# A change to a kernel

A Trainium2 kernel in Tile. Each change is traced through the code before it is run; then its result is given, and at the end why.

## The inputs

From the reference program:

~~~python
D_MODEL = 1024
BATCH = 1
SEQ = 512
DEPTH = 2
MIX_WIDTH = D_MODEL
PLE_DIM = 256
QBLOCK = 128
EPS = 1e-6
W_A = MIX_WIDTH // 4
POOL_WINDOWS = (2, 4, 8, 16)
N_POOL_GROUPS = 4
POOL_GC = W_A // N_POOL_GROUPS
W_B = MIX_WIDTH - W_A
DV_B = 128
H_B = W_B // DV_B
DK_B = DV_B // 2
B_ROT = DK_B // 4
ROPE_THETA = 500000.0
W_C = MIX_WIDTH // 2
DV_C = 128
H_C = W_C // DV_C
D_NOPE = 128
D_ROPE = 64
DQK_C = D_NOPE + D_ROPE
Q_LORA = 256
KV_LORA = 128
MLA_THETA = 10000.0
W_D = MIX_WIDTH - W_C
DK_D = 128
DV_D = 128
H_D = W_D // DV_D
CONV_K = 4
CHUNK = 64
CONV_CH = H_D * (2 * DK_D + DV_D)
EVEN_WIDTHS = (W_A, W_A, 2 * H_B * DK_B, 2 * H_B * DK_B, H_B * DV_B, W_B)
ODD_WIDTHS = (Q_LORA, KV_LORA, D_ROPE, W_C, CONV_CH, H_D, H_D, W_D)
N_MIXERS = 2
N_META = 16
BLOCK = 128
NEG_INF = -1e30
FOX_HEADS = 16
FOX_HEAD_DIM = D_MODEL // FOX_HEADS
FOX_IN = 3 * D_MODEL + FOX_HEADS
FOX_FORGET_BIAS = 2.0
HG_HEADS = 8
HG_KEY_DIM = 128
HG_VAL_DIM = D_MODEL // HG_HEADS
TOP_K = 2
def setup_inputs(seed=0):
    out = dict(first_inputs(seed))
    for name, value in second_inputs(seed + 1).items():
        if name != "x":
            out[name + "_2"] = value
    return out
def setup_inputs(seed=0):
    import zlib
    import numpy as np
    out = dict(_drawn_inputs(seed))
    spreads = {}
    factors = {'ev_pool_scale': 7.374,
     'ev_q_norm': 5.483,
     'ev_k_norm': 5.06,
     'ev_subln': 4.211,
     'od_q_a_norm': 8.0,
     'od_kv_a_norm': 8.0,
     'od_q_norm': 8.0,
     'od_k_norm': 8.0,
     'od_a_log': 2.766,
     'od_o_norm': 7.001,
     'meta_tokens_2': 3.446,
     'fox_norm_2': 6.846,
     'fox_b_f_2': 4.09,
     'fox_q_norm_2': 6.543,
     'fox_k_norm_2': 8.0,
     'hg_norm_2': 5.93,
     'hg_b_f_2': 29.049,
     'hg_lb_logits_2': 4.099,
     'hg_o_norm_2': 8.0,
     'moe_norm_2': 3.715,
     'moe_b_grp_2': 8.0,
     'moe_b_rt_2': 5.928}
    for name, (base, spread) in spreads.items():
        noise = np.random.default_rng([zlib.crc32(name.encode()), seed]).standard_normal(out[name].shape)
        drawn = base * np.exp(spread * noise) if base else spread * noise
        out[name] = jnp.asarray(drawn.astype(out[name].dtype))
    for name, factor in factors.items():
        out[name] = (out[name] * factor).astype(out[name].dtype)
    return out
~~~

## The kernel

This version passes the check below. Parts that the changes do not touch are left out, as marked.

~~~python
import math
from contextlib import ExitStack, contextmanager
import numpy as np
import concourse.bass as bass
import concourse.tile as tile
from concourse import mybir
from concourse._compat import with_exitstack
F32 = mybir.dt.float32
F32R = mybir.dt.float32r
BF = mybir.dt.bfloat16
I32 = mybir.dt.int32
AF = mybir.ActivationFunctionType
ALU = mybir.AluOpType
AX = mybir.AxisListType
PSUM = bass.MemoryType.PSUM
EPS = 1e-6
NEG = -1.0e30
P = 128
D = 1024
def bc(ap, shape):
    return ap.to_broadcast(shape)
class Kern:
    def __init__(self, ctx, tc, A, out):
        self.ctx, self.tc, self.nc, self.A, self.out = ctx, tc, tc.nc, A, out
# ... lines 25 to 31 stand in the diff
    def pool(self, name, bufs=1, **kw):
        return self.tc.tile_pool(name=name, bufs=bufs, reuse_waits="tile", **kw)
    def consts(self):
        nc, c = self.nc, self.const
        with self.pool("ctmp", 1) as t, self.pool("cps", 2, space=PSUM) as ps:
            io = t.tile([P, P], F32, name="io")
            nc.gpsimd.iota(io, pattern=[[1, P]], base=0, channel_multiplier=-1, allow_small_or_imprecise_dtypes=True)
            self.ident = c.tile([P, P], F32, name="ident")
            nc.vector.tensor_scalar(self.ident, io, 0.0, None, op0=ALU.is_equal)
            self.identb = c.tile([P, P], BF, name="identb")
            nc.vector.tensor_copy(self.identb, self.ident)
            self.maskU = c.tile([P, P], BF, name="maskU")
# ... lines 44 to 94 left out
        nc, A = self.nc, self.A
# ... lines 96 to 148 left out
    def rstd(self, pool, ss, n, name, eps=EPS):
# ... lines 150 to 155 left out
        for _ in range(3):
# ... lines 157 to 163 left out
    def split(self, hi, lo, src, hi_eng="act", lo_eng="pool"):
# ... lines 165 to 174 left out
        at = 0
# ... lines 176 to 181 left out
        per = min(nk, self.wcols // nw)
        sub = max(1, 1024 // nw)
        for k0 in range(0, nk, per):
# ... lines 185 to 196 left out
    def proj_tm(self, xh, xl, toks, W, n0, nw, evac, K=D, tile_outer=False):
        nc = self.nc
        nk = K // P
        def step(o, k, wh, wl, t0, tw):
            nc.tensor.matmul(o, xh[:, k, t0:t0 + tw], wh, start=(k == 0), stop=False)
            nc.tensor.matmul(o, xh[:, k, t0:t0 + tw], wl, start=False, stop=False)
            nc.tensor.matmul(o, xl[:, k, t0:t0 + tw], wh, start=False, stop=(k == nk - 1))
        if tile_outer:
            ws = list(self.w_stream(W, K, n0, nw))
            for i, (t0, tw) in enumerate(toks):
                ps = self.psmm.tile([P, 512], F32, name="mm")
                for k, wh, wl in ws:
                    step(ps[:tw, :nw], k, wh, wl, t0, tw)
                evac(i, ps[:tw, :nw])
            return
        ps = [self.psmm.tile([P, 512], F32, name="mm") for _ in toks]
        for k, wh, wl in self.w_stream(W, K, n0, nw):
            for i, (t0, tw) in enumerate(toks):
                step(ps[i][:tw, :nw], k, wh, wl, t0, tw)
        for i, (t0, tw) in enumerate(toks):
            evac(i, ps[i][:tw, :nw])
    def proj_fm(self, xh, xl, cuts, W, n0, nw, evac, K=D):
        nc = self.nc
        nk = K // P
        fs = [(f, min(P, nw - f)) for f in range(0, nw, P)]
        if not isinstance(cuts[0], list):
            cuts = [cuts] * len(fs)
        ps = [[self.psmm.tile([P, 512], F32, name="mm") for _ in cuts[a]] for a in range(len(fs))]
        for k, wh, wl in self.w_stream(W, K, n0, nw):
            for a, (f, fw) in enumerate(fs):
                for b, (t0, tw) in enumerate(cuts[a]):
                    o = ps[a][b][:fw, :tw]
                    nc.tensor.matmul(o, wh[:, f:f + fw], xh[:, k, t0:t0 + tw], start=(k == 0), stop=False)
                    nc.tensor.matmul(o, wh[:, f:f + fw], xl[:, k, t0:t0 + tw], start=False, stop=False)
                    nc.tensor.matmul(o, wl[:, f:f + fw], xh[:, k, t0:t0 + tw], start=False, stop=(k == nk - 1))
        for a, (f, fw) in enumerate(fs):
            for b, (t0, tw) in enumerate(cuts[a]):
                evac(a, b, ps[a][b][:fw, :tw])
    def to_fm(self, pool, src, nk, gain, xh, xl, tag, meta=None, kout=0, pst=None):
# ... lines 236 to 240 left out
            pt = pst.tile([P, 512], F32, name="tp")
# ... lines 242 to 246 left out
            pm = pst.tile([P, 512], F32, name="tp")
# ... lines 248 to 252 left out
    def evac_split(self, ps, hi, lo, g=None):
        nc = self.nc
        if g is None:
            nc.scalar.activation(hi, ps, AF.Copy)
            nc.vector.tensor_sub(lo, ps, hi.bitcast(F32))
        else:
            nc.scalar.activation(hi, ps, AF.Copy, scale=g)
            nc.vector.scalar_tensor_tensor(lo, ps, g, hi.bitcast(F32), op0=ALU.mult, op1=ALU.subtract)
    def norm_fm(self, pool, gname, xh, xl, tag, meta=False):
        nc = self.nc
        ss = pool.tile([P, 5], F32, name=tag + "ss")
# ... lines 264 to 345 left out
        cc, s2, half = self.rope[which]
# ... lines 347 to 353 left out
    def attn_scores_exp(self, pool, mms, n, tag, sums, bufs=3):
# ... lines 355 to 359 left out
        nm = pool.tile([P, 1], F32, name=tag + "nm", bufs=4)
# ... lines 361 to 365 left out
        nc, A, tc = self.nc, self.A, self.tc
        W = A["ev_w_in"][0]
        toks = [(i * P, P) for i in range(4)]
# ... lines 369 to 378 left out
            xh = xp.tile([P, 8, 512], F32R, name="xh")
            xl = xp.tile([P, 8, 512], F32R, name="xl")
# ... lines 381 to 401 left out
            og = sc.tile([P, 4, 6, 128], F32, name="og")
# ... lines 403 to 407 left out
                        def ev(i, ps):
                            if i % 2:
                                nc.scalar.activation(zf[:, i], ps, AF.Copy)
                            else:
                                nc.vector.tensor_copy(zf[:, i], ps)
                        self.proj_tm(xh, xl, toks, W, 512 + 768 * which + 384 * grp, 384, ev)
                        sq = wk.tile([P, 4, 6, 64], F32, name="sq", bufs=1)
                        ss = wk.tile([P, 4, 6], F32, name="ss")
# ... lines 416 to 426 left out
                            pt = self.pstp.tile([P, 512], F32, name="tp")
# ... lines 428 to 438 left out
                        def ev(i, ps):
                            if i % 2:
                                nc.scalar.activation(vt[i], ps, AF.Copy)
                            else:
                                nc.vector.tensor_copy(vt[i], ps)
# ... lines 444 to 449 left out
                            sm = wk.tile([P, 2], F32, name="sm", bufs=4)
# ... lines 451 to 462 left out
                            pt = self.pstp.tile([P, 512], F32, name="tp")
                            for j in range(i + 1):
                                nc.tensor.transpose(pt[:, j * P:(j + 1) * P], a[:, j * P:(j + 1) * P], self.ident)
                            aT = wk.tile([P, 512], F32, name="aT")
# ... lines 467 to 488 left out
                            t = wk.tile([P, 384], F32, name="gt", bufs=3)
# ... lines 490 to 537 left out
                    mh, ml = xp.tile([P, 8, 512], F32R, name="xh"), xp.tile([P, 8, 512], F32R, name="xl")
                    for a in range(2):
                        pa = self.psmm.tile([P, 512], F32, name="mm")
# ... lines 541 to 545 left out
                        pt = self.pstp.tile([P, 512], F32, name="tp")
# ... lines 547 to 561 left out
    def ple_proj(self, li, pool):
        nc, A = self.nc, self.A
        toks = [(i * P, P) for i in range(4)]
        pp = pool.tile([P, 4, D], F32, name="pp")
        wsp = getattr(self, "wsp", None)
        with self.pool("p_k", 1) as wk, self.pool("p_w", 2) as self.wsp:
# ... lines 568 to 575 left out
            for n0 in range(0, D, 512):
                def ev(i, ps):
                    nc.scalar.activation(pp[:, i, n0:n0 + 512], ps, AF.Copy, scale=0.5)
                self.proj_tm(pth, ptl, toks, A["ple_w_proj"][li], n0, 512, ev, K=256)
        self.wsp = wsp
        return pp
    def odd_layer(self):
        nc, A, tc = self.nc, self.A, self.tc
        W = A["od_w_in"][0]
        toks = [(i * P, P) for i in range(4)]
        alt = lambda i, dst, src: (nc.scalar.activation(dst, src, AF.Copy) if i % 2 else nc.vector.tensor_copy(dst, src))
        with ExitStack() as es:
            po = lambda name, bufs=1, **kw: es.enter_context(self.pool(name, bufs, **kw))
            sc = po("o_sc")
            keep = ExitStack()
# ... lines 591 to 597 stand in the diff
            xp = ro("o_x", 1, side="right")
            self.wsp = ro("o_wsp", 2, side="right")
            self.psmm = ro("o_mm", 4, space=PSUM)
            self.pstp = ro("o_tp", 2, space=PSUM)
            self.pss = ro("o_s", 1, space=PSUM)
            self.psn = ro("o_n1", 1, space=PSUM)
            xh = xp.tile([P, 8, 512], F32R, name="xh")
            xl = xp.tile([P, 8, 512], F32R, name="xl")
# ... lines 606 to 608 left out
            gn = sc.tile([P, 1], F32, name="o_gn")
# ... lines 610 to 623 left out
            cqh, cql = kp.tile([P, 2, 512], F32R, name="cqh"), kp.tile([P, 2, 512], F32R, name="cql")
            ckh, ckl = kp.tile([P, 1, 512], F32R, name="ckh"), kp.tile([P, 1, 512], F32R, name="ckl")
            self.lvl = self.level_masks(kp, 6, True, F32)
            kr = kp.tile([P, 4, 1, 64], F32, name="kr")
            ss1 = kp.tile([P, 4, 3], F32, name="ss1")
            with self.pool("o_p1", 2) as wk:
# ... lines 630 to 635 left out
                    sq = wk.tile([P, 512], F32, name="sq1")
# ... lines 637 to 652 left out
                    t = wk.tile([P, 512], F32, name="sq1")
# ... lines 654 to 656 left out
                    t = wk.tile([P, 512], F32, name="sq1")
                    nc.scalar.activation(t, ps, AF.Tanh, scale=0.5)
                    nc.vector.scalar_tensor_tensor(cg[a], t, 1.0, ps, op0=ALU.add, op1=ALU.mult)
                def conv(c):
                    def ev_c(a, b, ps):
                        f = 4 * c + a
                        x = wk.tile([P, 515], F32, name="cx", bufs=4)
                        nc.gpsimd.memset(x[:, 0:3], 0.0)
                        alt(1, x[:, 3:], ps)
                        y = (qT, kT, vT)[c][:, a]
                        nc.vector.tensor_scalar(y, x[:, 0:512], self.col("conv", f), None, op0=ALU.mult)
                        for j in range(1, 4):
                            nc.vector.scalar_tensor_tensor(y, x[:, j:j + 512], self.col("conv", 12 * j + f), y,
                                                           op0=ALU.mult, op1=ALU.add)
                        t = wk.tile([P, 512], F32, name="sq1")
                        self.silu2(y, t)
                    self.proj_fm(xh, xl, [(0, 512)], W, 960 + 512 * c, 512, ev_c)
# ... lines 674 to 689 stand in the diff
                nc.vector.tensor_scalar(n2[:, :, 1], n2[:, :, 1], 4.0 * EPS, None, op0=ALU.add)
                self.l2 = self.rstd(kp, n2, 1.0, "l2", eps=0.0)
            rs_.close()
            mx = ExitStack()
            mo = lambda name, bufs=1, **kw: mx.enter_context(self.pool(name, bufs, **kw))
            self.wraw, self.wcols, self.wsp = raw1, 768, wsp1
            self.psmm = self.pss = mo("o_mm1", 3, space=PSUM)
            self.stag = "mm"
            self.pstp = mo("o_tp1", 1, space=PSUM)
# ... lines 699 to 707 stand in the diff
            self.raw_pool(es, "o_raw2", 4)
            xp = po("o_x2", 1, side="right")
            self.wsp = po("o_wsp2", 4, side="right")
            self.psmm = po("o_mm2", 4, space=PSUM)
            self.pstp = po("o_tp2", 2, space=PSUM)
            pp = self.ple_proj(1, po("o_pp"))
            mh, ml = xp.tile([P, 8, 512], F32R, name="xh"), xp.tile([P, 8, 512], F32R, name="xl")
            for h in range(4):
                self.split(mh[:, h, :], ml[:, h, :], cg[h], lo_eng="dve")
            self.to_fm(sc, [od[:, i].rearrange("p a b -> p (a b)") for i in range(4)], 4, lambda k: on2, mh, ml, "of", kout=4)
# ... lines 718 to 724 stand in the diff
        qn = [wk.tile([P, 512], F32, name=f"qn{h}") for h in range(2)]
        kn = [wk.tile([P, 512], F32, name=f"kn{h}") for h in range(2)]
        qr = wk.tile([P, 512], F32, name="qr")
        krT = wk.tile([P, 512], F32, name="krT")
        vt = wk.tile([P, 4, 2, P], F32, name="vt", bufs=2)
        for which in range(2):
            w = (192, P)[which]
            z = wk.tile([P, 4, 2, 192], F32, name="zq", bufs=2)[:, :, :, 0:w]
            def ev(i, ps):
                if which == 0:
                    alt(i, z[:, i], ps.rearrange("p (a b) -> p a b", a=2))
                else:
                    pv = ps.rearrange("p (h a b) -> p h a b", h=2, a=2)
                    alt(i, z[:, i], pv[:, :, 0, :])
                    alt(i + 1, vt[:, i], pv[:, :, 1, :])
# ... lines 740 to 760 left out
            for a in range(3):
                pt = self.pstp.tile([P, 512], F32, name="tp")
                for i in range(4):
                    src = z[:, i, a, 0:P] if a < 2 else ro[:, i].rearrange("p a b -> p (a b)")
                    nc.tensor.transpose(pt[:, i * P:(i + 1) * P], src, self.ident)
                if which == 0 and a < 2:
# ... lines 767 to 772 stand in the diff
            for i in range(4):
                n = P * (i + 1)
                sm = wk.tile([P, 1], F32, name="sm", bufs=2)
# ... lines 776 to 781 left out
                pt = self.pstp.tile([P, 512], F32, name="tp")
                for j in range(i + 1):
                    nc.tensor.transpose(pt[:, j * P:(j + 1) * P], p[:, j * P:(j + 1) * P], self.ident)
                aT = wk.tile([P, 512], F32, name="aT", bufs=2)
# ... lines 786 to 794 left out
        T = lambda name: kp.tile([P, 4, 4], F32, name=name)
        W = lambda name: wk.tile([P, 4, 4], F32, name=name, bufs=1)
# ... lines 797 to 818 left out
    def delta(self, wk, qT, kT, vT, od, dg):
# ... lines 820 to 822 left out
        T = lambda name: wk.tile([P, 4, 4], F32, name=name)
# ... lines 824 to 829 left out
        S = wk.tile([P, 4, P], F32, name="S")
        nc.vector.memset(S, 0.0)
        mb = lambda m: bc(m[:, None, :], [P, 4, P])
# ... lines 833 to 845 stand in the diff
            for h in range(4):
                nc.scalar.activation(gt[:, h], gt[:, h], AF.Exp, bias=ngc[:, i, h:h + 1])
                nc.scalar.activation(L[:, h], L[:, h], AF.Exp, bias=gc[:, i, h:h + 1], scale=-1.0)
            nc.gpsimd.tensor_mul(qd, qT[:, :, sl], qd)
# ... lines 850 to 854 left out
            for h in range(4):
                nc.vector.scalar_tensor_tensor(L[:, h], pkk[:, h], b2[:, i, h:h + 1], L[:, h], op0=ALU.mult, op1=ALU.mult)
            nc.vector.tensor_mul(gt, pqk, gt)
            pk, pv = PS(), PS()
            for h in range(4):
# ... lines 860 to 866 stand in the diff
            nc.vector.tensor_mul(vb, pv, cb(hb))
            X, Z = B("X", 2), B("Z", 2)
            nc.vector.scalar_tensor_tensor(X, L, -1.0, mb(self.lvl[0]), op0=ALU.mult, op1=ALU.mult)
            nc.vector.tensor_add(X, X, mb(self.ident))
            pz = PS()
            for h in range(4):
# ... lines 873 to 879 stand in the diff
                    nc.tensor.matmul(py[:, h], M[:, h], Z[:, h], start=True, stop=True)
                Y = B("Y", 2)
                nc.scalar.activation(Y, py, AF.Copy)
# ... lines 883 to 885 left out
                if lv < 5:
# ... lines 887 to 889 left out
                    nc.vector.tensor_sub(X, X, px)
                nc.vector.tensor_sub(Z, Z, pd)
            pu, pw = PS(), PS()
            for h in range(4):
# ... lines 894 to 902 stand in the diff
                for h in range(4):
                    nc.tensor.matmul(pws[r, h], Wt[:, h, r], S[:, h], start=True, stop=True)
                vn = B("vn")
                nc.vector.tensor_sub(vn[r], U[r], pws[r])
                po_ = PS(self.psc)
# ... lines 908 to 916 left out
            sq = wk.tile([P, P], F32, name="osq")
            ss = wk.tile([P, 4], F32, name="oss")
            for h in range(4):
                nc.scalar.activation(sq, od[:, i, h], AF.Square, accum_out=ss[:, h:h + 1])
            nc.vector.tensor_mul(ss, ss, rq[:, i])
            nc.vector.tensor_mul(ss, ss, rq[:, i])
            r = self.rstd(wk, ss, 128, "or")
# ... lines 924 to 929 stand in the diff
        nc.vector.scalar_tensor_tensor(e, x, -1.0, x, op0=ALU.mult, op1=ALU.min)
        nc.scalar.activation(e, e, AF.Exp)
# ... lines 932 to 943 left out
    def fox_layer(self):
        nc, A, tc = self.nc, self.A, self.tc
        W = A["fox_w_in_2"][0]
# ... lines 947 to 963 stand in the diff
            nc.vector.scalar_tensor_tensor(gqk, self.col("fox_q_norm_2"), 0.125, self.col("fox_k_norm_2"),
                                           op0=ALU.mult, op1=ALU.mult)
            chl = sc.tile([P, T], F32R, name="chl")
            sel = sc.tile([P, 16], F32R, name="sel")
            mk16 = sc.tile([16, 16], F32, name="mk16")
            with self.pool("f_c", 1) as wk:
# ... lines 970 to 977 left out
                on = wk.tile([16, T], F32, name="on")
# ... lines 979 to 987 left out
                nc.vector.tensor_scalar(s1, io, -32.0, None, op0=ALU.is_equal)
                nc.vector.scalar_tensor_tensor(sel, io, 0.0, s1, op0=ALU.is_equal, op1=ALU.add)
# ... lines 990 to 1090 stand in the diff
        T = 528
        cuts = [(0, 264), (264, 264)]
        toks = [(16 + i * P, P) for i in range(4)] + [(0, 16)]
        with ExitStack() as es:
            po = lambda name, bufs=1, **kw: es.enter_context(self.pool(name, bufs, **kw))
# ... lines 1096 to 1104 left out
            xh = xp.tile([P, 8, T], F32R, name="xh")
            xl = xp.tile([P, 8, T], F32R, name="xl")
# ... lines 1107 to 1126 left out
            vm = sc.tile([16, D], F32, name="vm")
            ob = [sc.tile([P, 8, P], F32, name=f"ob{i}") for i in range(4)]
            for n0 in range(0, D, 512):
                def ev_v(i, ps):
                    nc.scalar.activation((vt[i] if i < 4 else vm)[:, n0:n0 + 512], ps, AF.Copy)
# ... lines 1132 to 1136 left out
                    def ev(a, b, ps):
                        if a == 0:
                            nc.scalar.activation(q, ps, AF.Silu)
                        else:
                            nc.scalar.activation(fb[:, 264 * b:264 * b + 264], ps, AF.Exp, bias=nbf[:, h:h + 1], scale=-1.0)
# ... lines 1142 to 1146 left out
                    sq = wk.tile([P, 8, P], F32, name="sq", bufs=1)
                    nc.gpsimd.tensor_mul(sq, ob[i], ob[i])
                    ss = wk.tile([P, 8], F32, name="ss")
# ... lines 1150 to 1162 left out
            mh, ml = xp.tile([P, 8, 512], F32R, name="xh"), xp.tile([P, 8, 512], F32R, name="xl")
            self.to_fm(sc, [o.rearrange("p a b -> p (a b)") for o in ob], 8, lambda k: self.col("hg_o_norm"), mh, ml, "gf")
            self.out_proj(mh, ml, A["hg_w_out_2"][0])
    def hg_head(self, wk, psa, h, q, fb, lb, lc, tiny, cont, vt, vm, ob):
        nc = self.nc
        T = 528
# ... lines 1169 to 1174 left out
        nc.scalar.activation(lf, fb, AF.Ln, bias=tiny)
# ... lines 1176 to 1181 left out
        at = 0
# ... lines 1183 to 1193 left out
        for lv in range(-1, 7):
            if lv < 0:
                lt, rt = kx, q
            else:
# ... lines 1198 to 1200 left out
                E = t5("E", 512)
# ... lines 1202 to 1218 left out
        pt = self.pstp.tile([P, 512], F32, name="tp")
# ... lines 1220 to 1225 left out
        S = t5("S", 512, bufs=1)
        pS = psa.tile([P, 512], F32, name="mm")
# ... lines 1228 to 1234 left out
        pO = self.psmm.tile([P, 512], F32, name="mm")
# ... lines 1236 to 1251 left out
        nc, A, tc = self.nc, self.A, self.tc
        meta = li == 0
# ... lines 1254 to 1256 left out
        T = 4 * P + (16 if meta else 0)
# ... lines 1258 to 1300 left out
                oh = wk.tile([P, 5, 256], F32R, name="oh", bufs=1)
# ... lines 1302 to 1334 left out
                    pt = pa.tile([P, 512], F32, name="pt")
# ... lines 1336 to 1386 left out
    def overflow(self, li, nt, hs, hh, hl, D1, D2, rws, cnt, nbi):
        nc, A, tc = self.nc, self.A, self.tc
        rows = [P] * 4 + [16]
        T = 4 * P + (16 if nt == 5 else 0)
# ... lines 1391 to 1394 left out
        with tc.If(nb > 0):
            with self.pool("v_k", 1) as wk, self.pool("v_p", 1, space=PSUM) as ps:
# ... lines 1397 to 1399 left out
                V, X = wk.tile([P, 32, 8], F32, name="V"), wk.tile([P, 32, 8], F32, name="X")
# ... lines 1401 to 1430 left out
                    oh = wk.tile([P, 5, 64], F32R, name="oh")
# ... lines 1432 to 1497 left out
    def route(self, wk, ps, li, nt, hs, hh, hl, D1, D2, G1, G2, rws, cnt, nbi):
        nc, A = self.nc, self.A
# ... lines 1500 to 1506 left out
        ss = wk.tile([P, 5], F32, name="ss")
# ... lines 1508 to 1523 left out
                pt = ps.tile([P, 512], F32, name="tp")
# ... lines 1525 to 1537 left out
        S = lambda n, k: wk.tile([P, 5, k], F32, name=n)
# ... lines 1539 to 1542 left out
        R = lambda n: wk.tile([P, 5], F32, name=n)
# ... lines 1544 to 1558 left out
        nc.vector.tensor_reduce(gs, ge, axis=AX.X, op=ALU.add)
# ... lines 1560 to 1588 left out
        before = wk.tile([P, P], F32, name="before")
        nc.gpsimd.iota(before, pattern=[[1, P]], base=0, channel_multiplier=-1, allow_small_or_imprecise_dtypes=True)
        nc.vector.tensor_scalar(before, before, 0.0, None, op0=ALU.is_gt)
        pr = ps.tile([P, 512], F32, name="tp")
# ... lines 1593 to 1615 left out
        nc.vector.tensor_reduce(nbf, F, axis=AX.XY, op=ALU.add)
        nc.vector.tensor_copy(nbi, nbf)
        for x, v in enumerate((D1, D2, G1, G2)):
            pr = ps.tile([P, 512], F32, name="tp")
            for i in range(4):
                nc.tensor.matmul(pr[:, i * P:(i + 1) * P], bc(v[:, i:i + 1], [P, P]), self.ident, start=True, stop=True)
            nc.scalar.activation(rws[:, x, 0:512], pr, AF.Copy)
            if nt == 5:
# ... lines 1624 to 1630 stand in the diff
        for n0 in range(0, D, 512):
# ... lines 1632 to 1638 stand in the diff
        hh, hl = xp.tile([P, 8, 512], F32R, name="xh"), xp.tile([P, 8, 512], F32R, name="xl")
        self.to_fm(wk, self.h, 8, None, hh, hl, "ph")
        for n0 in range(0, D, 512):
            def ev(i, ps):
                t = wk.tile([P, 512], F32, name="sg", bufs=4)
                h = self.h[i][:, n0:n0 + 512]
                nc.scalar.activation(t, ps, AF.Tanh, scale=0.5)
                nc.vector.scalar_tensor_tensor(t, t, 1.0, pp[:, i, n0:n0 + 512], op0=ALU.add, op1=ALU.mult)
                nc.vector.tensor_add(h, h, t)
            self.proj_tm(hh, hl, toks, A["ple_w_gate"][li], n0, 512, ev, tile_outer=(n0 > 0))
    def program(self):
# ... lines 1650 to 1663 stand in the diff
@with_exitstack
def tile_kernel(ctx: ExitStack, tc: tile.TileContext, A, out):
    Kern(ctx, tc, A, out).program()
# ... lines 1667 to 1675 left out
def kernel(**inputs):
# ... lines 1677 to 1688 left out
    for i, (shape, dtype) in enumerate(_OUTS):
        dt = _mybir.dt.from_np(_np.dtype(dtype))
        outs.append(nc.dram_tensor(f"out_{i}_dram", shape, dt, kind="ExternalOutput").ap())
# ... lines 1692 to 1695 left out
~~~

## The check

Each version is built for the chip and then run in the instruction-level simulator with its race detector on. The run must end, and the outputs must be finite and agree with the reference within bounds. A version can fail by a data race, a semaphore race, a deadlock, NaN or inf, wrong values, a read of memory that it has not written, or a refusal by the build. The simulator fills memory that was never written with NaN and refuses most reads of bytes that still belong to an earlier tile. Tile gives a tile its slot at its first write; tiles of one tag take their slots in the order in which the code first writes them, while other ready work may be reordered; a deadlock over slots is found when the kernel is built. The race detector takes semaphore waits and drains, with what follows from them, as order. Queue order serves between TensorE's matmuls and transposes, except in the row-tile case below; on another engine it does not order a compute instruction's write after an earlier compute instruction's read, whatever the distance. It also counts as data races, when nothing orders them, two engines on one PSUM bank and 32-partition quadrant, reads included; two matmuls from different row tiles of one tiling mode into one bank and quadrant; and two Pool instructions in which different Q7 cores both read or both write the same 16 partitions, the cores being counted from each operand's start partition. A wait on an engine's compute instruction covers its earlier compute instructions. Most reads of SBUF or PSUM bytes last written under another tensor's name are refused, padding included.

## Change 1, to the kernel above

~~~diff
--- before.py
+++ after.py
@@ -25,7 +25,6 @@
         self.const = ctx.enter_context(self.pool("const", 1))
         self.hp = ctx.enter_context(self.pool("hp", 1))
         self.h = [self.hp.tile([P, D], F32, name=f"h{i}") for i in range(4)]
-        self.hm = self.hp.tile([16, D], F32, name="hm")
         self.uid = 0
     def raw_pool(self, es, name, bufs, cols=2048):
         self.wraw, self.wcols = es.enter_context(self.pool(name, bufs, side="right")), cols
@@ -591,7 +590,7 @@
             kp = keep.enter_context(self.pool("o_keep", 1))
             rs_ = ExitStack()
             ro = lambda name, bufs=1, **kw: rs_.enter_context(self.pool(name, bufs, **kw))
-            self.raw_pool(keep, "o_raw1", 2, 768)
+            self.raw_pool(keep, "o_raw1", 1, 768)
             raw1 = self.wraw
             wsp1 = keep.enter_context(self.pool("o_wsp1", 1, side="right"))
             self.raw_pool(rs_, "o_raw", 3)
@@ -674,16 +673,18 @@
                 conv(0)
                 conv(1)
                 self.proj_tm(xh, xl, toks, W, 2504, 512, ev_dg)
-                conv(2)
-                self.proj_fm(xh, xl, [(0, 512)], W, 448, 512, ev_cg)
                 pn = self.psn.tile([P, 512], F32, name="n")
-                for c in range(2):
+                def sumsq(c):
                     for a in range(4):
-                        t = wk.tile([P, 512], F32, name="sq1")
-                        nc.scalar.activation(t, (qT, kT)[c][:, a], AF.Square)
+                        t = wk.tile([P, 515], F32, name="cx", bufs=4)
+                        nc.scalar.activation(t[:, 0:512], (qT, kT)[c][:, a], AF.Square)
                         for i in range(4):
                             j = (i * 2 + c) * 4 + a
                             nc.tensor.matmul(pn[:, j:j + 1], t[:, i * P:(i + 1) * P], self.ones[:, 0:1], start=True, stop=True)
+                sumsq(0)
+                conv(2)
+                sumsq(1)
+                self.proj_fm(xh, xl, [(0, 512)], W, 448, 512, ev_cg)
                 n2 = wk.tile([P, 4, 2, 4], F32, name="n2", bufs=1)
                 nc.vector.tensor_copy(n2.rearrange("p i c h -> p (i c h)"), pn[:, :32])
                 nc.vector.tensor_scalar(n2[:, :, 0], n2[:, :, 0], 128.0, 512.0 * EPS, op0=ALU.mult, op1=ALU.add)
@@ -699,9 +700,11 @@
             self.psd = mo("o_d1", 2, space=PSUM)
             self.psc = mo("o_c1", 2, space=PSUM)
             ml_, dl = mo("o_mla", 1), mo("o_dl", 1)
-            self.mla_pair(ml_, 0, cqh, cql, ckh, ckl, kr, ss1, gn, gq, cg)
+            mprep = lambda g: self.mla_prep(ml_, g, cqh, cql, ckh, ckl, kr, ss1, gn, gq)
+            m0 = mprep(0)
             self.delta(dl, qT, kT, vT, od, dg)
-            self.mla_pair(ml_, 1, cqh, cql, ckh, ckl, kr, ss1, gn, gq, cg)
+            self.mla_attend(ml_, 0, cg, *m0)
+            self.mla_attend(ml_, 1, cg, *mprep(1))
             mx.close()
             keep.close()
             self.stag = "s"
@@ -718,7 +721,7 @@
             self.out_proj(mh, ml, A["od_w_out"][0])
             with self.pool("o_ple", 1) as wk:
                 self.ple(1, xp, wk, pp)
-    def mla_pair(self, wk, g, cqh, cql, ckh, ckl, kr, ss1, gn, gq, cg):
+    def mla_prep(self, wk, g, cqh, cql, ckh, ckl, kr, ss1, gn, gq):
         nc, A = self.nc, self.A
         toks = [(i * P, P) for i in range(4)]
         alt = lambda i, dst, src: (nc.scalar.activation(dst, src, AF.Copy) if i % 2 else nc.vector.tensor_copy(dst, src))
@@ -767,6 +770,9 @@
                     nc.vector.tensor_scalar(qn[a], pt, gn, None, op0=ALU.mult)
                 else:
                     nc.scalar.activation(((qn + [qr]), (kn + [krT]))[which][a], pt, AF.Copy)
+        return qn, qr, kn, krT, vt
+    def mla_attend(self, wk, g, cg, qn, qr, kn, krT, vt):
+        nc = self.nc
         for a in range(2):
             b = 64 * a
             po_ = self.psmm.tile([P, 512], F32, name="mm")
@@ -833,13 +839,13 @@
         def PS(pool=None):
             t = (pool or self.psd).tile([P, 512], F32, name="c" if pool is self.psc else "d")
             return t.rearrange("p (h c) -> p h c", h=4)
-        for i in range(4):
+        B = lambda name, bufs=1: wk.tile([P, 4, P], F32, name=name, bufs=bufs)
+        def prep(i):
             sl = slice(i * P, (i + 1) * P)
-            B = lambda name, bufs=1: wk.tile([P, 4, P], F32, name=name, bufs=bufs)
             pgr = PS()
             for h in range(4):
                 nc.tensor.matmul(pgr[:, h], bc(g[:, i, h:h + 1], [P, P]), self.trib, start=True, stop=True)
-            gt, L, qd = B("gt", 2), B("L", 2), B("qd", 2)
+            gt, L, qd = B("gt", 3), B("L", 2), B("qd", 3)
             nc.vector.tensor_add(gt, pgr, mb(self.madd))
             nc.vector.tensor_add(L, pgr, mb(self.mstr))
             nc.scalar.activation(qd, pgr, AF.Exp)
@@ -860,7 +866,7 @@
                 nc.tensor.transpose(pk[:, h], kT[:, h, sl], self.ident)
             for h in range(4):
                 nc.tensor.transpose(pv[:, h], vT[:, h, sl], self.ident)
-            kbe, kdec, vb = B("kbe"), B("kdec", 2), B("vb")
+            kbe, kdec, vb = B("kbe"), B("kdec", 3), B("vb")
             cb = lambda t: bc(t[:, i, :, None], [P, 4, P])
             nc.vector.tensor_mul(kbe, pk, cb(be))
             nc.vector.tensor_mul(kdec, pk, cb(kd))
@@ -873,7 +879,7 @@
                 nc.tensor.transpose(pz[:, h], X[:, h], self.ident)
             nc.scalar.activation(Z, pz, AF.Copy)
             for lv in range(1, 6):
-                M = B("M", 2)
+                M = B("M")
                 (nc.vector if lv == 1 else nc.gpsimd).tensor_mul(M, L, mb(self.lvl[lv]))
                 py = PS()
                 for h in range(4):
@@ -894,9 +900,11 @@
                 nc.tensor.matmul(pu[:, h], Z[:, h], vb[:, h], start=True, stop=True)
             for h in range(4):
                 nc.tensor.matmul(pw[:, h], kbe[:, h], Z[:, h], start=True, stop=True)
-            U, Wt = B("U", 2), B("Wt", 2)
+            U, Wt = B("U", 3), B("Wt", 3)
             nc.scalar.activation(U, pu, AF.Copy)
             nc.scalar.activation(Wt, pw, AF.Copy)
+            return U, Wt, qd, gt, kdec
+        def chain(i, U, Wt, qd, gt, kdec):
             for c in range(2):
                 r = slice(64 * c, 64 * c + 64)
                 pws = PS(self.psc)
@@ -924,6 +932,11 @@
             nc.vector.tensor_mul(r, r, rq[:, i])
             nc.vector.tensor_mul(od[:, i], od[:, i], bc(r[:, :, None], [P, 4, P]))
             nc.gpsimd.tensor_mul(od[:, i], od[:, i], dg[:, i])
+        pre = [prep(0)]
+        for i in range(4):
+            if i < 3:
+                pre.append(prep(i + 1))
+            chain(i, *pre[i])
     def softplus(self, wk, out, x, shp, tag):
         nc = self.nc
         e, u, d = (wk.tile(shp, F32, name=tag + n) for n in "eud")
@@ -947,17 +960,22 @@
         T = 528
         cuts = [(0, 264), (264, 264)]
         toks = [(16 + i * P, P) for i in range(4)] + [(0, 16)]
+        alt = lambda i, dst, src: (nc.scalar.activation(dst, src, AF.Copy) if i % 2 else nc.vector.tensor_copy(dst, src))
         with ExitStack() as es:
             po = lambda name, bufs=1, **kw: es.enter_context(self.pool(name, bufs, **kw))
-            self.raw_pool(es, "f_raw", 4)
+            self.raw_pool(es, "f_raw", 2)
             xp = po("f_x", 1, side="right")
-            self.wsp = po("f_wsp", 2, side="right")
+            self.wsp = po("f_wsp", 4, side="right")
             sc = po("f_sc")
-            self.psmm = po("f_mm", 5, space=PSUM)
+            self.psmm = po("f_mm", 3, space=PSUM)
             self.pstp = po("f_tp", 1, space=PSUM)
-            self.pss = po("f_s", 2, space=PSUM)
+            self.pss = po("f_s", 3, space=PSUM)
+            pso = po("f_po", 1, space=PSUM)
+            nc.scalar.preload_act_table_set("natural_log_exp_and_others")
             xh = xp.tile([P, 8, T], F32R, name="xh")
             xl = xp.tile([P, 8, T], F32R, name="xl")
+            mh = sc.tile([P, 8, T], F32R, name="mh")
+            ml = sc.tile([P, 8, T], F32R, name="ml")
             with self.pool("f_n", 1) as npool:
                 self.norm_fm(npool, "fox_norm", xh, xl, "f", meta=True)
             gqk = sc.tile([P, 1], F32, name="gqk")
@@ -990,101 +1008,137 @@
                 nc.vector.tensor_scalar(mk16, io[:16], 0.0, NEG, op0=ALU.is_gt, op1=ALU.mult)
             vt = [sc.tile([P, D], F32, name=f"v{i}") for i in range(4)]
             vm = sc.tile([16, D], F32, name="vm")
-            for n0 in range(0, D, 512):
-                def ev_v(i, ps):
-                    nc.scalar.activation((vt[i] if i < 4 else vm)[:, n0:n0 + 512], ps, AF.Copy)
-                self.proj_tm(xh, xl, toks, W, 2048 + n0, 512, ev_v)
-            oh = po("f_o", 1)
-            mh = oh.tile([P, 8, T], F32R, name="mh")
-            ml = oh.tile([P, 8, T], F32R, name="ml")
-            with self.pool("f_wk", 2) as wk:
-                for c in range(8):
-                    qk = {}
-                    def ev_q(a, b, ps):
-                        if b == 0:
-                            qk[a] = wk.tile([P, T], F32, name="qk"[a] + "T", bufs=2)
-                        d = qk[a][:, 264 * b:264 * b + 264]
-                        nc.scalar.activation(d, ps, AF.Copy)
-                        sq = wk.tile([P, 264], F32, name="sq", bufs=2)
-                        nc.gpsimd.tensor_mul(sq, d, d)
-                        pq = self.pss.tile([P, 512], F32, name="s")[:, :264]
+            qm, km = sc.tile([P, 8, 16], F32, name="qm"), sc.tile([P, 8, 2, 16], F32, name="km")
+            nc.gpsimd.memset(km, 0.0)
+            wk = po("f_wk", 2)
+            def qk_pair(c):
+                out = []
+                for a in range(2):
+                    d = wk.tile([P, T], F32, name="qk"[a] + "T", bufs=2)
+                    def ev(_, b, ps):
+                        x = d[:, 264 * b:264 * b + 264]
+                        sq = wk.tile([P, 264], F32, name="sq")
+                        nc.scalar.activation(sq, ps, AF.Square)
+                        nc.vector.tensor_copy(x, ps)
+                        pq = self.psmm.tile([P, 512], F32, name="mm")[:, :264]
                         nc.tensor.matmul(pq, self.blk, sq, start=True, stop=True)
                         nc.scalar.activation(sq, pq, AF.Ln, bias=self.epsc, scale=1.0 / 64)
                         nc.scalar.activation(sq, sq, AF.Exp, scale=-0.5)
                         if a == 0:
-                            nc.vector.scalar_tensor_tensor(d, d, gqk, sq, op0=ALU.mult, op1=ALU.mult)
+                            nc.vector.scalar_tensor_tensor(x, x, gqk, sq, op0=ALU.mult, op1=ALU.mult)
                         else:
-                            nc.gpsimd.tensor_mul(d, d, sq)
-                    self.proj_fm(xh, xl, cuts, W, [(P * c, P), (D + P * c, P)], 256, ev_q)
-                    self.fox_pair(wk, c, qk[0], qk[1], vt, vm, chl, sel, mk16, mh, ml)
-            self.out_proj(mh, ml, A["fox_w_out_2"][0], meta=True)
-    def fox_pair(self, wk, c, qT, kT, vt, vm, chl, sel, mk16, mh, ml):
-        nc = self.nc
-        po_ = self.psmm.tile([P, 512], F32, name="mm")
-        pom = self.psmm.tile([P, 512], F32, name="mm")
-        for a in range(2):
-            h = 2 * c + a
-            r = slice(64 * a, 64 * a + 64)
-            vs = slice(64 * h, 64 * h + 64)
-            sl = bc(sel[:, h:h + 1], [P, P])
-            ptm = self.psmm.tile([P, 512], F32, name="mm")
-            aTs = []
-            s = self.pss.tile([P, 512], F32, name="s")[:16, :16]
-            nc.tensor.matmul(s, qT[r, 0:16], kT[r, 0:16], start=True, stop=False)
-            nc.tensor.matmul(s, sl[:, :16], chl[:, 0:16], start=False, stop=True)
-            sm = wk.tile([16, 16], F32, name="sm16")
-            nc.vector.tensor_add(sm, s, mk16)
-            nm = wk.tile([16, 1], F32, name="nm16")
-            nc.vector.tensor_reduce(nm, sm, axis=AX.X, op=ALU.max, negate=True)
-            su = wk.tile([16, 1], F32, name="su16")
-            nc.scalar.activation(sm, sm, AF.Exp, bias=nm, accum_out=su)
-            nc.vector.reciprocal(su, su)
-            nc.vector.tensor_scalar(sm, sm, su, None, op0=ALU.mult)
-            pt = self.pstp.tile([P, 512], F32, name="tp")
-            nc.tensor.transpose(pt[:16, :16], sm, self.ident[:16, :16])
-            smT = wk.tile([16, 16], F32, name="sm16T")
-            nc.vector.tensor_copy(smT, pt[:16, :16])
-            nc.tensor.matmul(pom[r, 0:16], vm[:, vs], smT, start=True, stop=True)
-            for i in range(4):
-                n = 16 + P * (i + 1)
-                pieces = [(0, n)] if n <= 512 else [(0, 264), (264, n - 264)]
-                p = wk.tile([P, 528], F32, name="p", bufs=3)
-                nm = wk.tile([P, 2], F32, name="nm", bufs=4)
-                su = wk.tile([P, 2], F32, name="su", bufs=4)
-                ss = []
-                for j, (s0, sw) in enumerate(pieces):
-                    s = self.pss.tile([P, 512], F32, name="s")
-                    last = j == len(pieces) - 1
-                    nc.tensor.matmul(s[:, :sw], qT[r, 16 + i * P:16 + i * P + P], kT[r, s0:s0 + sw], start=True, stop=False)
-                    nc.tensor.matmul(s[:, :sw], sl, chl[:, s0:s0 + sw], start=False, stop=not last)
-                    if last:
-                        nc.tensor.matmul(s[:, sw - P:sw], self.identb, self.maskU, start=False, stop=True)
-                    nc.vector.tensor_reduce(nm[:, j:j + 1], s[:, :sw], axis=AX.X, op=ALU.max, negate=True)
-                    ss.append(s)
-                if len(pieces) == 2:
-                    nc.vector.tensor_tensor(nm[:, 0:1], nm[:, 0:1], nm[:, 1:2], op=ALU.min)
-                for j, (s0, sw) in enumerate(pieces):
-                    nc.scalar.activation(p[:, s0:s0 + sw], ss[j][:, :sw], AF.Exp, bias=nm[:, 0:1], accum_out=su[:, j:j + 1])
-                if len(pieces) == 2:
-                    nc.vector.tensor_add(su[:, 0:1], su[:, 0:1], su[:, 1:2])
-                nc.vector.reciprocal(su[:, 0:1], su[:, 0:1])
-                nc.vector.tensor_scalar(p[:, :n], p[:, :n], su[:, 0:1], None, op0=ALU.mult)
-                nc.tensor.transpose(ptm[:16, i * P:(i + 1) * P], p[:, 0:16], self.ident)
+                            nc.gpsimd.tensor_mul(x, x, sq)
+                        if b == 0 and a == 0:
+                            nc.gpsimd.tensor_copy(qm[:, c], x[:, 0:16])
+                        elif b == 0:
+                            for r in range(2):
+                                nc.gpsimd.tensor_copy(km[64 * r:64 * r + 64, c, r], x[64 * r:64 * r + 64, 0:16])
+                    self.proj_fm(xh, xl, cuts, W, a * D + P * c, P, ev)
+                    out.append(d)
+                return out
+            def v_proj():
+                for n0 in range(0, D, 512):
+                    def ev_v(i, ps):
+                        alt(i, (vt[i] if i < 4 else vm)[:, n0:n0 + 512], ps)
+                    self.proj_tm(xh, xl, toks, W, 2048 + n0, 512, ev_v, tile_outer=True)
+            def attend(c, qT, kT):
+                pot = pso.tile([P, 512], F32, name="o").rearrange("p (a i d) -> p a i d", a=2, i=4)
+                su = wk.tile([P, 2, 4], F32, name="su")
+                for i in range(4):
+                    n = 16 + P * (i + 1)
+                    k0 = 0 if i < 3 else 16
+                    w = n - k0
+                    ss = [self.pss.tile([P, 512], F32, name="s") for _ in range(2)]
+                    sl = [bc(sel[:, 2 * c + a:2 * c + a + 1], [P, P]) for a in range(2)]
+                    qs = [qT[64 * a:64 * a + 64, 16 + i * P:16 + i * P + P] for a in range(2)]
+                    for a in range(2):
+                        nc.tensor.matmul(ss[a][:, :w], qs[a], kT[64 * a:64 * a + 64, k0:n], start=True, stop=False)
+                    for a in range(2):
+                        nc.tensor.matmul(ss[a][:, :w], sl[a], chl[:, k0:n], start=False, stop=False)
+                        nc.tensor.matmul(ss[a][:, w - P:w], self.identb, self.maskU, start=False, stop=True)
+                    if k0:
+                        sm = self.pss.tile([P, 512], F32, name="s")
+                        nc.tensor.matmul(sm[:, 0:32], qT[:, 16 + i * P:16 + i * P + P], km[:, c], start=True, stop=False)
+                        for a in range(2):
+                            nc.tensor.matmul(sm[:, 16 * a:16 * a + 16], sl[a], chl[:, 0:16], start=False, stop=(a == 1))
+                    nm = wk.tile([P, 2, 2], F32, name="nm", bufs=3)
+                    for a in range(2):
+                        nc.vector.tensor_reduce(nm[:, 0, a:a + 1], ss[a][:, :w], axis=AX.X, op=ALU.max, negate=True)
+                    if k0:
+                        nc.vector.tensor_reduce(nm[:, 1], sm[:, 0:32].rearrange("p (a k) -> p a k", a=2), axis=AX.X,
+                                                op=ALU.max, negate=True)
+                        nc.vector.tensor_tensor(nm[:, 0], nm[:, 0], nm[:, 1], op=ALU.min)
+                        s2 = wk.tile([P, 2], F32, name="s2")
+                    for a in range(2):
+                        h = 2 * c + a
+                        vs = slice(64 * h, 64 * h + 64)
+                        p = wk.tile([P, T], F32, name="p", bufs=3)
+                        nc.scalar.activation(p[:, k0:n], ss[a][:, :w], AF.Exp, bias=nm[:, 0, a:a + 1], accum_out=su[:, a, i:i + 1])
+                        if k0:
+                            nc.scalar.activation(p[:, 0:16], sm[:, 16 * a:16 * a + 16], AF.Exp, bias=nm[:, 0, a:a + 1],
+                                                 accum_out=s2[:, a:a + 1])
+                        pt = self.pstp.tile([P, 512], F32, name="tp")
+                        for j in range(i + 1):
+                            nc.tensor.transpose(pt[:, j * P:(j + 1) * P], p[:, 16 + j * P:16 + (j + 1) * P], self.ident)
+                        tm = sm[:16, 256 + P * a:256 + P * a + P] if k0 else pt[:16, (i + 1) * P:(i + 2) * P]
+                        nc.tensor.transpose(tm, p[:, 0:16], self.ident)
+                        aT = wk.tile([P, 512], F32, name="aT", bufs=3)
+                        aTm = wk.tile([16, P], F32, name="aTm", bufs=3)
+                        alt(1, aT[:, :P * (i + 1)], pt[:, :P * (i + 1)])
+                        alt(0, aTm, tm)
+                        nc.tensor.matmul(pot[:, a, i], aTm, vm[:, vs], start=True, stop=False)
+                        for j in range(i + 1):
+                            nc.tensor.matmul(pot[:, a, i], aT[:, j * P:(j + 1) * P], vt[j][:, vs], start=False, stop=(j == i))
+                    if k0:
+                        nc.vector.tensor_add(su[:, :, 3], su[:, :, 3], s2)
+                nc.vector.reciprocal(su, su)
+                og = wk.tile([P, 4, 2, 64], F32, name="og")
+                nc.vector.tensor_mul(og.rearrange("p i a d -> p a i d"), pot, bc(su[:, :, :, None], [P, 2, 4, 64]))
+                return og
+            def gather(c, og):
                 pt = self.pstp.tile([P, 512], F32, name="tp")
-                for j in range(i + 1):
-                    nc.tensor.transpose(pt[:, j * P:(j + 1) * P], p[:, 16 + j * P:16 + (j + 1) * P], self.ident)
-                aT = wk.tile([P, 512], F32, name="aT", bufs=4)
-                nc.scalar.activation(aT[:, :P * (i + 1)], pt[:, :P * (i + 1)], AF.Copy)
-                aTs.append(aT)
-            aTm = wk.tile([16, 512], F32, name="aTm", bufs=2)
-            nc.vector.tensor_copy(aTm, ptm[:16])
-            for i in range(4):
-                o = po_[r, i * P:(i + 1) * P]
-                nc.tensor.matmul(o, vm[:, vs], aTm[:, i * P:(i + 1) * P], start=True, stop=False)
-                for j in range(i + 1):
-                    nc.tensor.matmul(o, vt[j][:, vs], aTs[i][:, j * P:(j + 1) * P], start=False, stop=(j == i))
-        self.evac_split(po_, mh[:, c, 16:], ml[:, c, 16:])
-        self.evac_split(pom[:, 0:16], mh[:, c, 0:16], ml[:, c, 0:16])
+                for i in range(4):
+                    nc.tensor.transpose(pt[:, i * P:(i + 1) * P], og[:, i].rearrange("p a d -> p (a d)"), self.ident)
+                self.evac_split(pt, mh[:, c, 16:], ml[:, c, 16:])
+            cur = qk_pair(0)
+            v_proj()
+            for c in range(8):
+                og = attend(c, *cur)
+                if c < 7:
+                    cur = qk_pair(c + 1)
+                gather(c, og)
+            self.fox_meta(wk, qm, km, vm, chl, sel, mk16, mh, ml)
+            self.out_proj(mh, ml, A["fox_w_out_2"][0], meta=True, tile_outer=True)
+    def fox_meta(self, wk, qm, km, vm, chl, sel, mk16, mh, ml):
+        nc = self.nc
+        s = self.pss.tile([P, 512], F32, name="s")
+        for c in range(8):
+            nc.tensor.matmul(s[:16, 32 * c:32 * c + 32], qm[:, c], km[:, c], start=True, stop=False)
+            for h in (2 * c, 2 * c + 1):
+                nc.tensor.matmul(s[:16, 16 * h:16 * h + 16], bc(sel[:, h:h + 1], [P, 16]), chl[:, 0:16],
+                                 start=False, stop=(h % 2 == 1))
+        sv = s[:16, 0:256].rearrange("p (h k) -> p h k", h=16)
+        p = wk.tile([16, 16, 16], F32, name="mp", bufs=1)
+        nc.vector.tensor_add(p, sv, bc(mk16[:, None, :], [16, 16, 16]))
+        mx, su = wk.tile([16, 16], F32, name="mmx", bufs=1), wk.tile([16, 16], F32, name="msu", bufs=1)
+        nc.vector.tensor_reduce(mx, p, axis=AX.X, op=ALU.max)
+        nc.vector.tensor_sub(p, p, bc(mx[:, :, None], [16, 16, 16]))
+        nc.scalar.activation(p, p, AF.Exp)
+        nc.vector.tensor_reduce(su, p, axis=AX.X, op=ALU.add)
+        nc.vector.reciprocal(su, su)
+        nc.vector.tensor_mul(p, p, bc(su[:, :, None], [16, 16, 16]))
+        pt = self.pss.tile([P, 512], F32, name="s")
+        for h in range(16):
+            nc.tensor.transpose(pt[:16, 16 * h:16 * h + 16], p[:, h], self.ident[:16, :16])
+        pT = wk.tile([16, 256], F32, name="mpT", bufs=1)
+        nc.vector.tensor_copy(pT, pt[:16, 0:256])
+        pom = self.pss.tile([P, 512], F32, name="s")
+        for h in range(16):
+            c, a = divmod(h, 2)
+            nc.tensor.matmul(pom[64 * a:64 * a + 64, 16 * c:16 * c + 16], vm[:, 64 * h:64 * h + 64], pT[:, 16 * h:16 * h + 16],
+                             start=True, stop=True)
+        pv = pom[:, 0:128].rearrange("p (c q) -> p c q", c=8)
+        self.evac_split(pv, mh[:, :, 0:16], ml[:, :, 0:16])
     def hgrn_layer(self):
         nc, A, tc = self.nc, self.A, self.tc
         W = A["hg_w_in_2"][0]
@@ -1624,7 +1678,7 @@
                 pr = ps.tile([P, 512], F32, name="pl")
                 nc.tensor.matmul(pr[:, 0:16], bc(v[:16, 4:5], [16, P]), self.ident[:16, :16], start=True, stop=True)
                 nc.vector.tensor_copy(rws[:, x, 512:528], pr[:, 0:16])
-    def out_proj(self, mh, ml, W, meta=False):
+    def out_proj(self, mh, ml, W, meta=False, tile_outer=False):
         nc = self.nc
         off = 16 if meta else 0
         toks = [(off + i * P, P) for i in range(4)] + ([(0, 16)] if meta else [])
@@ -1632,7 +1686,7 @@
             def ev(i, ps):
                 h = self.h[i][:, n0:n0 + 512] if i < 4 else self.hm[:, n0:n0 + 512]
                 nc.vector.tensor_add(h, h, ps)
-            self.proj_tm(mh, ml, toks, W, n0, 512, ev)
+            self.proj_tm(mh, ml, toks, W, n0, 512, ev, tile_outer=tile_outer)
     def ple(self, li, xp, wk, pp):
         nc, A = self.nc, self.A
         toks = [(i * P, P) for i in range(4)]
@@ -1650,14 +1704,16 @@
         nc, A = self.nc, self.A
         for i in range(4):
             nc.sync.dma_start(self.h[i], A["x"][0, i * P:(i + 1) * P, :])
-        nc.sync.dma_start(self.hm, A["meta_tokens_2"])
         self.consts()
         self.rope_tables()
         self.even_layer()
         self.odd_layer()
-        self.fox_layer()
-        self.moe_layer(0)
-        self.hgrn_layer()
+        with self.pool("meta") as mp:
+            self.hm = mp.tile([16, D], F32, name="hm")
+            nc.sync.dma_start(self.hm, A["meta_tokens_2"])
+            self.fox_layer()
+            self.moe_layer(0)
+            self.hgrn_layer()
         self.moe_layer(1)
         for i in range(4):
             nc.sync.dma_start(self.out[0, i * P:(i + 1) * P, :], self.h[i])
~~~

### Trace

1. The diff, hunk by hunk.
- `__init__`, `program`: `hm` moves from `hp` into a pool `meta` around fox, moe(0), hgrn.
- `o_raw1`: bufs 2 to 1.
- Odd layer: `sumsq(c)` interleaved with `conv(2)`; its scratch moves from tag `sq1` to `cx`; `pn` is unchanged in columns.
- `mla_pair` splits into `mla_prep` and `mla_attend`, placed around `delta`.
- `delta` splits into `prep` and `chain`; `gt`, `qd`, `kdec`, `U`, `Wt` go to 3 slots, `M` to 1.
- Fox pools: `f_raw` 2, `f_wsp` 4; PSUM `f_mm` 3, `f_tp` 1, `f_s` 3, `f_po` 1; a table preload; `mh`, `ml` move to `sc`.
- Fox body: new `qk_pair`, `v_proj`, `attend`, `gather`, `fox_meta`, tiles `qm`, `km`.
- `out_proj` gains `tile_outer`.

2. `hm`. It is written by the DMA before `fox_layer`. `moe_layer(1)` has `meta = li == 0` false, so it uses no meta rows. Any other use of `hm` there is in lines left out.

3. `sumsq`. Does a new `start=True` spoil earlier columns of `pn`? Each matmul is a single group with `j = (i*2+c)*4+a`, 0 to 31, and nothing accumulates. The Trainium skill, "PSUM — Partial Sum Buffer", states that `first_mm` clears bits, not data, so the columns survive. `qT` and `kT` are final after `conv(0)` and `conv(1)`. Each `cx` tile is read right after its write, so four slots recycle.

4. MLA order. `qn0`, `qn1`, `kn0`, `kn1`, `qr`, `krT` have one slot each. `mprep(1)` is evaluated after `mla_attend(0)` is traced, and attend 0 reads only `m0`, so those slots free. `delta` uses `psd` and `psc` in the printed lines. The weight stream under one raw slot is left out.

5. Delta pipeline. The order is prep0, prep1, chain0, prep2, chain1, prep3, chain2, chain3. At most two sets await a chain when a third is written: prep3 takes prep0's slot, which chain0 frees. `M` in one slot is read by `py` within its own level. `kbe` and `vb` die inside `prep`. No cycle appears. Growth is five tags of 2 KiB less one for `M`, 8 KiB, against a smaller raw pool and no `hm`; the total cannot be formed.

6. Fox PSUM. The banks sum to 3 + 1 + 3 + 1 = 8. In `qk_pair`, `proj_fm` with `nw = P` takes two `mm` tiles; `pq` for b=0 takes the third; `pq` for b=1 needs the first, freed after `Square` and `tensor_copy` of b=0. Those two engines read one bank, and Tile serializes such pairs within a tile.

7. `tile_outer=True`. `ws = list(self.w_stream(W, K, n0, nw))` keeps all 8 k-slices live over five token tiles. With `wcols` 2048 and `nw` 512, `per = 4` and `sub = 2`, which suggests four split tiles, matching `f_wsp` 4. The passing `ple` call has the same `o_wsp2` 4. The allocating lines 185 to 196 are left out. Each token takes one `mm` tile in turn.

8. `km`. It is zeroed whole by `memset`, then `km[64r:64r+64, c, r]` is copied from the same partitions of `x`. Input and output start at the same partition, so the Q7 cores counted from each start match. The r=0 and r=1 copies touch disjoint partitions. The memset has core 4 writing partitions 64–79; the r=1 copy, counted from start 64, has core 0 writing them. These share a tile and overlapping bytes, so Tile tracks a write-after-write. A sharper pair: `gpsimd.tensor_mul(x, x, sq)` reads partitions 64–79 with core 4, and the r=1 copy reads them with core 0. That copy reads what the multiply wrote, so a dependency exists and needs a semaphore wait. For b=1 the multiply follows the r=1 copy of b=0 on Pool, on columns 264–527 of the same partitions: disjoint bytes, no printed dependency. The rule as stated names partitions, so this pair remains a possible race.

9. Scores in `attend`. The K=64 matmuls for a=0 (rows 0–63) and a=1 (rows 64–127) go to `ss[0]` and `ss[1]`, separate banks. Widths are 144, 272, 400, and for i=3 `w = 528-16 = 512`, one bank. At i=3, `ss[0]`, `ss[1]`, `sm` fill all three `s` slots. `sm` opens with one `start=True` over columns 0–31, and both selector matmuls add inside it.

10. The transpose into `sm`. `tm = sm[:16, 256+128a : 384+128a]` clears bits of that bank after the score group is closed, and columns 0–31 keep their data for the a=1 `Exp`. For i<3, `tm` lies at `pt` columns 128(i+1) to 128(i+2), at most 512. `alt(1)` and `alt(0)` read one bank on two engines, serialized by Tile.

11. Groups in `pot`. All eight groups share one bank. The order is (a0,i0), (a1,i0), (a0,i1) and so on; each is traced whole before the next starts. The opening matmul `matmul(pot[:, a, i], aTm, vm[:, vs], start=True)` has K=16, a 32-row tile at row 0, and the followers have K=128. Could the group for a=1 start inside the group for a=0? All write one tile, with disjoint columns. For a=1, `aTm` depends on `pt`, whose single slot frees only after a=0's `aT` and `aTm` copies, except at i=3 where `tm` is in `sm`. There `aTm` for a=1 does not need `pt`, so the inputs of its `start=True` could be ready while a=0's four followers, which wait on the ScalarE copy of `aT`, are pending. Whether the bank tracker keeps TensorE writers of one bank in traced order decides it. The removed code had several groups in `po_` with all inputs ready together, which does not test this. A reorder would give wrong sums; it is possible, not certain.

12. Normalisation. `su[:, a, i]` is written for all eight pairs; `s2` is added at i=3 before the reciprocal. `og` is token-major, and `gather` transposes it to features a·64+d, matching `mh[:, c, 16:]`.

13. `fox_meta`. Each c opens columns 32c to 32c+31 and two selector matmuls add at 16h, inside that range; the groups share a bank with all inputs ready, so priority order holds. `pom` writes partitions 0–63 and 64–127 from row tile 0 only, and columns 0–127 are fully written before `evac_split`. `s`, `pt`, `pom` fit three slots.

14. Space. Fox drops two raw slots and adds two split slots plus small tiles; `mh`, `ml` now live from the start of `sc`. The total cannot be formed from the printed lines.

15. Weighing. No fault is certain on every schedule. Possible ones, in the order met: SBUF space in the odd or fox layer, a slot cycle in the unseen weight stream, the Pool core pair of step 8, the `pot` interleave of step 11. The riskiest new access is the transpose into `sm`, closed by its columns starting at `256 + P * a`. The forecast is a pass, with real risk.

Verdict before the run: it passes the check (chance of passing: 57 in 100).

### Result

The version passed the check.

## Why change 1 passed

A near version failed with a data race:

~~~text
PsumBankConflict: PSUM bank conflict (core 0): PE WRITE(s_8029) and the earlier PE WRITE(s_8029) both use PSUM bank 5, partitions 0-31, and nothing orders them: the earlier instruction is PE instruction #4073 and engine PE is only synchronized with PE instructions through #4062. PSUM collision: two Tensor Engine matmuls from different row tiles (stationary operands at SBUF partitions 0 and 64, tiling mode 64x128) write the same PSUM bank quadrant (partitions 0-127 and 0-127) without ordering. The PE array runs different row tiles of one tiling mode concurrently; on trn2 this is NRT error 1004 (PSUM_COLLISION) at 4 or more fp32 columns per matmul and silently wrong sums at 1-2 columns.
[cut]
~~~

From that version to this one:

~~~diff
--- before.py
+++ after.py
@@ -1009,5 +1009,6 @@
             vt = [sc.tile([P, D], F32, name=f"v{i}") for i in range(4)]
             vm = sc.tile([16, D], F32, name="vm")
-            qm, km = sc.tile([P, 8, 16], F32, name="qm"), sc.tile([P, 8, 16], F32, name="km")
+            qm, km = sc.tile([P, 8, 16], F32, name="qm"), sc.tile([P, 8, 2, 16], F32, name="km")
+            nc.gpsimd.memset(km, 0.0)
             wk = po("f_wk", 2)
             def qk_pair(c):
@@ -1028,6 +1029,9 @@
                         else:
                             nc.gpsimd.tensor_mul(x, x, sq)
-                        if b == 0:
-                            nc.gpsimd.tensor_copy((qm, km)[a][:, c], x[:, 0:16])
+                        if b == 0 and a == 0:
+                            nc.gpsimd.tensor_copy(qm[:, c], x[:, 0:16])
+                        elif b == 0:
+                            for r in range(2):
+                                nc.gpsimd.tensor_copy(km[64 * r:64 * r + 64, c, r], x[64 * r:64 * r + 64, 0:16])
                     self.proj_fm(xh, xl, cuts, W, a * D + P * c, P, ev)
                     out.append(d)
@@ -1055,8 +1059,7 @@
                     if k0:
                         sm = self.pss.tile([P, 512], F32, name="s")
+                        nc.tensor.matmul(sm[:, 0:32], qT[:, 16 + i * P:16 + i * P + P], km[:, c], start=True, stop=False)
                         for a in range(2):
-                            o = sm[:, 16 * a:16 * a + 16]
-                            nc.tensor.matmul(o, qs[a], kT[64 * a:64 * a + 64, 0:16], start=True, stop=False)
-                            nc.tensor.matmul(o, sl[a], chl[:, 0:16], start=False, stop=True)
+                            nc.tensor.matmul(sm[:, 16 * a:16 * a + 16], sl[a], chl[:, 0:16], start=False, stop=(a == 1))
                     nm = wk.tile([P, 2, 2], F32, name="nm", bufs=3)
                     for a in range(2):
@@ -1110,10 +1113,9 @@
         nc = self.nc
         s = self.pss.tile([P, 512], F32, name="s")
-        for h in range(16):
-            c, a = divmod(h, 2)
-            r = slice(64 * a, 64 * a + 64)
-            o = s[:16, 16 * h:16 * h + 16]
-            nc.tensor.matmul(o, qm[r, c], km[r, c], start=True, stop=False)
-            nc.tensor.matmul(o, bc(sel[:, h:h + 1], [P, 16]), chl[:, 0:16], start=False, stop=True)
+        for c in range(8):
+            nc.tensor.matmul(s[:16, 32 * c:32 * c + 32], qm[:, c], km[:, c], start=True, stop=False)
+            for h in (2 * c, 2 * c + 1):
+                nc.tensor.matmul(s[:16, 16 * h:16 * h + 16], bc(sel[:, h:h + 1], [P, 16]), chl[:, 0:16],
+                                 start=False, stop=(h % 2 == 1))
         sv = s[:16, 0:256].rearrange("p (h k) -> p h k", h=16)
         p = wk.tile([16, 16, 16], F32, name="mp", bufs=1)
~~~

The easiest place to break was the meta-key scores of two heads sharing one PSUM bank. The Trainium skill, "PSUM — Partial Sum Buffer", states that different row tiles may not write one bank at once; the message states the same rule for "stationary operands at SBUF partitions 0 and 64, tiling mode 64x128".

In the near version, `matmul(o, qs[a], kT[64 * a:64 * a + 64, 0:16], start=True, ...)` ran for a=0 and a=1 with K=64 and M=128, both into `sm`, a tile of tag `s`, on partitions 0–127. That is likely the pair behind `s_8029`: the output span 0-127 fits `attend`, while the similar pair in `fox_meta` writes only `s[:16]`.

This version replaces both by one K=128 matmul, `matmul(sm[:, 0:32], qT[:, ...], km[:, c], start=True, ...)`. `km` is block-diagonal: `memset(km, 0.0)`, then `km[64 * r:64 * r + 64, c, r]` is filled, so columns 16r to 16r+15 contract only head r's 64 features. `fox_meta` gets the same form with `qm[:, c], km[:, c]`. The remaining K=64 score matmuls keep rows 0 and 64 apart by writing `ss[0]` and `ss[1]`, two live tiles in two banks. Nothing here was run on a chip.

The trace in hindsight. Step 9 decided it: "separate banks" for the K=64 pair and one `start=True` over columns 0–31 of `sm`; step 8 traced the zeroed `km`, without saying that it exists to avoid the row-tile collision.

Two mislead. Step 11 left the `pot` order open; Tile gives two TensorE writes to one bank of one tile queue order only, which is enough here, where all of them are in row tile 0. Step 15 named the transpose into `sm` as the riskiest new access, while the near version failed on the meta-key score matmuls.

Steps 2, 4, 5, 7 and 14 rested on left-out lines; step 7's four split tiles was a guess. The pass settles, for this build and simulator run, SBUF space, the weight-stream slots, the `pot` interleave of step 11 and the Pool pair of step 8, which the detector did not report; on the chip these are not run.

To carry over. When per-head matmuls with K=64 from partitions 0 and 64 are packed into one PSUM tile, check the bank each writes: give each row tile its own tile, or use one K=128 matmul against a zeroed block-diagonal operand.
